# A change to a kernel

A Trainium2 kernel in raw Bass. Each change is traced through the code before it is run; then its result is given, and at the end why.

## The inputs

From the reference program:

~~~python
D_MODEL = 1024
BATCH = 1
SEQ = 1024
DEPTH = 1
DEC_BATCH = 8
DEC_SEQ = 1
PAST_LEN = 4096
PAGE_SIZE = 128
N_META = 16
SB_HEADS = 8
SB_HEAD_DIM = 64
SB_WIDTH = SB_HEADS * SB_HEAD_DIM
SB_BLOCK = 128
SB_SCALE = SB_HEAD_DIM ** -0.5
SB_BIAS_INIT = -6.0
HG_HEADS = 4
HG_DK = 128
HG_DV = 128
HG_KW = HG_HEADS * HG_DK
HG_VW = HG_HEADS * HG_DV
HG_CHUNK = 64
HG_SCALE = HG_DK ** -0.5
MIX_WIDTH = SB_WIDTH + HG_VW
IN_WIDTH = 3 * SB_WIDTH + 2 * HG_KW + 2 * HG_VW
SPLITS = (SB_WIDTH, 2 * SB_WIDTH, 3 * SB_WIDTH, 3 * SB_WIDTH + HG_KW,
          3 * SB_WIDTH + 2 * HG_KW, 3 * SB_WIDTH + 2 * HG_KW + HG_VW)
PEER_HEADS = 8
PEER_N_KEYS = 128
PEER_N_EXPERTS = PEER_N_KEYS * PEER_N_KEYS
PEER_QDIM = 256
PEER_HALF = PEER_QDIM // 2
PEER_TOPK = 16
PEER_BLOCK = 128
DN_ALPHA = (2.0 * DEPTH) ** 0.25
DN_BETA = (8.0 * DEPTH) ** -0.25
EPS = 1e-5
kernel_name = 'hymba_sb_hgrn2_peer_step'
F32 = jnp.float32
~~~

The reference program's inputs, by name, type and shape:

~~~text
x_prompt: float32 [1, 1024, 1024]
x_sample: float32 [8, 1, 1024]
cache_k: float32 [1, 320, 128, 8, 64]
cache_v: float32 [1, 320, 128, 8, 64]
state_hgrn: float32 [1, 8, 4, 128, 128]
page_table: int32 [8, 32]
meta_tokens: float32 [16, 1024]
emb_ln_g: float32 [1024]
emb_ln_b: float32 [1024]
w_in: float32 [1, 1024, 3584]
sb_bias: float32 [1, 8]
lb_param: float32 [2, 512]
sb_norm_g: float32 [1, 512]
hg_norm_g: float32 [1, 512]
w_out: float32 [1, 1024, 1024]
ln1_g: float32 [1, 1024]
ln1_b: float32 [1, 1024]
w_pq: float32 [1, 1024, 2048]
peer_sub_keys: float32 [1, 8, 2, 128, 128]
peer_u: float32 [1, 16384, 1024]
peer_v: float32 [1, 16384, 1024]
ln2_g: float32 [1, 1024]
ln2_b: float32 [1, 1024]
~~~

## The kernel

This version passes the check below. Parts that the changes do not touch are left out, as marked.

~~~python
import concourse.bass as bass
from concourse import mybir
from contextlib import ExitStack, contextmanager
F32 = mybir.dt.float32
I32 = mybir.dt.int32
U32 = mybir.dt.uint32
ALU = mybir.AluOpType
ACT = mybir.ActivationFunctionType
AX = mybir.AxisListType
P = 128
D = 1024
SEQ, N_META, N_SAMPLE = 1024, 16, 8
N_PROMPT = N_META + SEQ
SAMPLE0 = N_PROMPT
N_ROWS = SAMPLE0 + N_SAMPLE
NB = -(-N_ROWS // P)
ROWS = NB * P
MIX_ROWS = N_META + NB * P
SB_HEADS, SB_DIM = 8, 64
# ... lines 20 to 24 left out
DC = D // P
# ... lines 26 to 29 left out
PEER_HEADS, N_KEYS, TOPK, HALF = 8, 128, 16, 128
# ... lines 31 to 35 left out
def stage_semaphores(nc, prefix):
    mine = []
    def sem(name):
        mine.append(nc.alloc_semaphore(name=prefix + name))
        return mine[-1]
# ... lines 41 to 49 left out
def normalise(nc, dve, out, x, mean, rstd, gain, shift):
    nc.vector.tensor_scalar(out, x, mean, rstd, ALU.subtract, ALU.mult)
# ... lines 52 to 70 left out
def identity_matrix(nc, pool, m):
    nc.gpsimd.memset(m, 0.0)
    pool.drain()
    nc.gpsimd.affine_select(out=m, in_=m, compare_op=ALU.not_equal, fill=1.0, base=0,
                            pattern=[[-1, m.shape[1]]], channel_multiplier=1)
# ... lines 76 to 84 left out
RUN = 8
GROUP_PAGES = P * RUN // PAGE
GROUPS = PAGES // GROUP_PAGES
# ... lines 88 to 113 left out
def project_and_decode(nc, io, scr):
    w_in = io["w_in"][0].rearrange("(c p) n -> p c n", p=P)
    xp, xs, meta = io["x_prompt"][0], io["x_sample"].rearrange("b t d -> (b t) d"), io["meta_tokens"]
    xn_scr, proj, o_sb = scr["xn"], scr["proj"], scr["o_sb"]
    pages = {kv: io["cache_" + kv][0].rearrange("n (r k) h d -> (n r) (k h d)", k=RUN) for kv in "kv"}
    W, NW, NS, R, XR = W_COLS, len(COL_ORDER), N_SAMPLE, KV_TILES, 3
# ... lines 120 to 122 left out
    last = N_PROMPT - (NB - 1) * P
# ... lines 124 to 126 left out
    early = COL_ORDER.index(I_HG)
# ... lines 128 to 135 left out
    for i, c0 in enumerate(COL_ORDER):
# ... lines 137 to 146 left out
    item_of = lambda n: PAIR_ITEMS * (f_groups + q_groups).index(units[n][1]) % (2 * PAIR_ITEMS) + 3 * units[n][2] + units[n][3]
# ... lines 148 to 153 left out
    KEY_I = COL_ORDER.index(K_SB)
# ... lines 155 to 160 left out
    I_STORED = [(STAGED.index(i) % 2, 16 * (STAGED.index(i) // 2 + 1)) for i, c0 in enumerate(COL_ORDER) if I_HG <= c0 < I_HG + HG_WIDTH]
# ... lines 162 to 168 left out
    tile_k = lambda s, g: GATHERS.index(("k", s, g))
    tile_v = lambda s, g: GATHERS.index(("v", s, g))
    with ExitStack() as ctx:
        sb = lambda n, s, d=F32: ctx.enter_context(nc.sbuf_tensor("pd_" + n, s, d))
        pb = lambda n, s: ctx.enter_context(nc.psum_tensor("pd_" + n, s, F32))
        sem = ctx.enter_context(stage_semaphores(nc, "pd_"))
        x_all = sb("x", [P, XR * D])
        x = [x_all[:, u * D:(u + 1) * D] for u in range(XR)]
# ... lines 177 to 188 left out
        gain, shift = gates[:, 0:D], gates[:, D:2 * D]
        page = gates[:, 2 * D:2 * D + NC * GROUP_PAGES].bitcast(I32)
        own = gates[:, 2 * D + NC * GROUP_PAGES:2 * D + 2 * NC * GROUP_PAGES].rearrange("p (c j) -> p c j", j=GROUP_PAGES)
# ... lines 192 to 205 left out
        var, rstd, n_t, n_bits = sb("var", [P, 1]), sb("rstd", [P, 1]), sb("n_t", [P, 1]), sb("n_bits", [P, 1], U32)
        kv = [sb(f"kv{n}", [P, RW]) for n in range(R)]
        zero = kv[R - 1][:, 0:D]
# ... lines 209 to 212 left out
        shape = [P, GROUPS, SB_HEADS, RUN]
        z = [sb(f"z{j}", shape) for j in range(2)]
        ez, soft, scan, keep, xe = (sb(n, shape) for n in ("ez", "soft", "scan", "keep", "xe"))
        wt = [sb(f"wt{j}", shape) for j in range(2)]
        later, after = sb("later", [P, GROUPS, SB_HEADS]), sb("after", [P, GROUPS, SB_HEADS])
# ... lines 218 to 244 left out
        def _(sp):
            def load_x(p):
# ... lines 247 to 255 left out
                else:
                    sp.wait_ge(pad_ready, 1)
                    sp.dma_start(x[u][0:last, :], xp[SEQ - last:SEQ, :]).then_inc(x_loaded[u], 16)
                    sp.dma_start(x[u][last:last + NS, :], xs).then_inc(x_loaded[u], 16)
# ... lines 260 to 396 left out
        def _(act):
            act.preload_act_table_set("natural_log_exp_and_others")
            flat = lambda t: t[:, :, :, :].rearrange("p g h k -> p (g h k)")
            def turned(p):
                b = order[p]
                for h in range(2):
                    act.wait_ge(t_ready[h], p + 1)
                    nc.scalar.copy(xnT[:, 4 * h:4 * h + 4, b * P:(b + 1) * P],
# ... lines 405 to 419 left out
            def projected(n):
                kind, i, a, r = units[n]
                j = i % 2
                if n == evicts_from[i] and i in STAGED[4:6]:
                    act.wait_ge(factors_ready, PAIR_ITEMS * (STAGED.index(i) - 3))
                if n == evicts_from[i] and i in STAGED[2:]:
                    act.wait_ge(stage_stored[j], 16 * (STAGED.index(i) // 2))
# ... lines 427 to 432 left out
                elif kind == "f":
# ... lines 434 to 441 left out
                    act.sem_inc(sig_ready, 1)
# ... lines 443 to 456 left out
                elif kind == "sample":
                    nc.scalar.copy(q_rows[:, a * W:(a + 1) * W], ps[n % NPS][0:NS, 0:W]).then_inc(ps_used, 1)
# ... lines 459 to 461 left out
                else:
                    nc.scalar.copy(stage[j][:, a, :], ps[n % NPS][:, 0:W]).then_inc(ps_used, 1)
# ... lines 464 to 473 left out
            def turned_keys(m):
# ... lines 475 to 482 left out
                nc.scalar.copy(keysT[:, :, b * P:(b + 1) * P], ps_t[h][:, 0:2 * P].rearrange("p (c t) -> p c t", c=2)).then_inc(kT_used[h], 1)
# ... lines 484 to 500 left out
            for n in range(N_UNIT + LATE):
# ... lines 502 to 509 left out
                if n - 1 in key_units:
                    turned_keys(key_units.index(n - 1))
# ... lines 512 to 516 left out
        def _(pe):
# ... lines 518 to 569 left out
            def values(s, g):
# ... lines 571 to 581 left out
                if g == GROUPS - 1:
                    pe.drain().then_inc(o_ready, 1)
                    pe.sem_inc(v_done, 1)
# ... lines 585 to 601 left out
            def state_outputs(b):
# ... lines 603 to 610 left out
                if b == NS - 1:
                    pe.sem_inc(o_s_ready, 1)
            pe.wait_ge(consts, 1)
            done = 0
            for n in range(N_UNIT + LATE):
# ... lines 616 to 620 left out
                if n - 1 in key_units:
                    turn_keys(key_units.index(n - 1))
# ... lines 623 to 634 left out
        def _(dve):
            flat = lambda t: t[:, :, :, :].rearrange("p g h k -> p (g h k)")
            def embed(b):
# ... lines 638 to 642 left out
                inverse_root(nc, dve, rstd[:, :], var[:, :], n_t[:, :], n_bits[:, :])
                nc.vector.scalar_tensor_tensor(out=x[u][:, :], in0=x[u][:, :], scalar=mv[:, 0:1], in1=gain, op0=ALU.subtract, op1=ALU.mult)
                dve.drain()
                nc.vector.scalar_tensor_tensor(out=x[u][:, :], in0=x[u][:, :], scalar=rstd[:, :], in1=shift, op0=ALU.mult, op1=ALU.add)
                dve.drain().then_inc(xn_ready, 1)
            def find_rows():
# ... lines 649 to 660 left out
                nc.vector.tensor_copy(bias[:, :, :, :], bias8[:, :].rearrange("p (g h k) -> p g h k", g=1, k=1).broadcast_to(shape))
# ... lines 662 to 851 left out
SECOND = 32
PAIR_ROWS = SECOND + CHUNK
N_PAIR = N_CHUNK // 2
SECOND = 32
PAIR_ROWS = SECOND + CHUNK
R_TILES = 13
FB = SEQ // P
SAMPLE_BLOCK = FB
MIX_GROUPS = ((0,), (1, 2), (3, 4, 5), (6, 7, SAMPLE_BLOCK))
# ... lines 861 to 866 stand in the diff
def front_steps():
    scale, score, attend = {}, {}, {}
    attention = {1: (7, 10), 2: (29, 9)}
    plan = {1: (0, 3, 2), 2: (17, 21, 1), 3: (38, 42, 1)}
    for a, (first, steps) in attention.items():
        slots = range(-ATT_LEAD, len(attention_tiles(a)) + ATT_TRAIL)
        each = -(-len(slots) // steps)
        for n, t in enumerate(slots):
            attend.setdefault(first + n // each, []).append((a, t))
    for g, (scale_from, score_from, per_step) in plan.items():
        for i, b in enumerate(MIX_GROUPS[g]):
            scale[scale_from + i] = b
        for hd in range(PEER_HEADS):
            score.setdefault(score_from + hd // per_step, []).append((g, hd))
    mix = {k + 1: b for k, b in scale.items()}
    turn = {k + 2: b for k, b in scale.items()}
    return scale, mix, turn, score, attend
ATT_LEAD, ATT_TRAIL = 3, 3
HEAD_SLOTS, HEAD_PAIRS = 8, 15
def head_slots():
    slots = list(range(-ATT_LEAD, len(attention_tiles(0)) + ATT_TRAIL))
    rest, places = slots[HEAD_SLOTS:], 2 * HEAD_PAIRS
    cut = [rest[n * len(rest) // places:(n + 1) * len(rest) // places] for n in range(places)]
# ... lines 890 to 892 left out
def attention_tiles(g):
    top = attention_blocks(g)[-1]
    return [(pair, kb, s) for pair in range(SB_HEADS // 2) for kb in range(top, -2, -1) for s in range(2)]
def stream(nc, io, scr):
    o_sb, o_hg, proj, xn_scr, h_scr, score, tail = (scr[n] for n in ("o_sb", "o_hg", "proj", "xn", "h", "score", "tail"))
    u_rows, v_rows = io["peer_u"][0], io["peer_v"][0]
    K, H, NS, R = TOPK, PEER_HEADS, N_SAMPLE, R_TILES
    SCALE, MIX, TURN, SCORE, ATTEND = front_steps()
    TILES = [attention_tiles(g) for g in range(len(ATT_GROUPS))]
    TILE0 = [sum(len(t) for t in TILES[:g]) for g in range(len(ATT_GROUPS))]
    ATT_OF = {b: a for a, blocks in enumerate(ATT_GROUPS) for b in blocks}
    ATT_OF[SAMPLE_BLOCK] = len(ATT_GROUPS) - 1
    scored_ahead = lambda a: sum(ATT_OF[blocks[0]] < a for blocks in MIX_GROUPS)
    att_cols = lambda g: P * len(attention_blocks(g))
    PAIRS = SB_HEADS // 2
    LOAD_PAIR = {}
    for k, slots in ATTEND.items():
        for g, t in slots:
            per_pair = len(TILES[g]) // PAIRS
            if t >= 0 and t % per_pair == 0 and t // per_pair + 2 < PAIRS:
                LOAD_PAIR.setdefault(max(x for x in ATTEND if (g, t + per_pair - 2) in ATTEND[x]), []).append((g, t // per_pair + 2))
    for g in range(1, len(ATT_GROUPS)):
        LOAD_PAIR[min(x for x in ATTEND if ATTEND[x][0][0] == g) - 1] = [(g, 0), (g, 1)]
    SEEN_AT = 3 * SB_DIM
    GROUP_OF = {b: (g, i) for g, blocks in enumerate(MIX_GROUPS) for i, b in enumerate(blocks)}
    tokens = lambda b: NS if b == SAMPLE_BLOCK else P
    group_tokens = lambda g: sum(tokens(b) for b in MIX_GROUPS[g])
# ... lines 920 to 925 stand in the diff
    row_sv = lambda s: 32 * SAMPLE_AFTER + K + H + s
    read_at = {H * b + H + 1: b for b in range(FB - 1) if H * (b + 1) != SAMPLE_AFTER}
    read_at[SAMPLE_AFTER + 1] = SAMPLE_BLOCK
    FIRST_SLOTS, WITHIN_SLOTS, OUTPUT_SLOTS = head_slots()
    FREE = [k not in ATTEND and k not in MIX for k in range(STEPS)]
    H_COPY = [k for k in range(STEPS) if FREE[k] and (k % H == 0 or not FREE[k - 1])]
    copies_upto = lambda k: sum(c <= k for c in H_COPY)
    mixes_before = lambda k: 1 + sum(x < k for x in MIX)
    tiles_before = lambda k: TILE0[1] + sum(0 <= t < len(TILES[g]) for x in ATTEND if x < k for g, t in ATTEND[x])
# ... lines 935 to 937 left out
    with ExitStack() as ctx:
        sb = lambda n, s, d=F32: ctx.enter_context(nc.sbuf_tensor("st_" + n, s, d))
        pb = lambda n, s: ctx.enter_context(nc.psum_tensor("st_" + n, s, F32))
        sem = ctx.enter_context(stage_semaphores(nc, "st_"))
        ring = sb("rows", [P, R * D])
        rows = [ring[:, n * D:(n + 1) * D] for n in range(R)]
        w_out = sb("w_out", [P, DC, D])
        keysT = sb("keysT", [P, 2 * H, N_KEYS + 1])
        gain1, shift1, gain2, shift2 = (sb(n, [P, D]) for n in ("gain1", "shift1", "gain2", "shift2"))
# ... lines 947 to 962 left out
        def carve(n, width):
            c0 = carved["n"]
            carved["n"] = c0 + n * width
            assert carved["n"] <= (R - 2) * D
# ... lines 967 to 989 left out
        xn = sb("xn", [P, D])
        sums, inv_n, rms = sb("sums", [P, 5]), sb("inv_n", [P, 5]), sb("rms", [P, 5])
        m, mT = sb("m", [P, D]), sb("mT", [P, DC, P])
        hst = sb("hst", [P, D])
        one = sb("one", [P, 1])
        sc_out = [sb(f"sc_out{j}", [P, SCW]) for j in range(3)]
        q_stat = sb("q_stat", [P, 3, 2, H, 2])
        q_rstd = [sb(f"q_rstd{j}", [P, 3, H, 2]) for j in range(2)]
# ... lines 998 to 1001 left out
        var, rstd, n_t, n_bits = sb("var", [P, 8]), sb("rstd", [P, 8]), sb("n_t", [P, 8]), sb("n_bits", [P, 8], U32)
        h = [sb(f"h{j}", [P, D]) for j in range(2)]
        y = sb("y", [P, D])
# ... lines 1005 to 1010 left out
        sc = [sb(f"sc{j}", [P, SCW]) for j in range(2)]
        rest = sb("rest", [P, 2 * N_KEYS])
        top, top_i, top_f = sb("top", [P, 2, K]), sb("top_i", [P, 2, K], U32), sb("top_f", [P, 2, K])
        cand, best_i = sb("cand", [P, K, K]), sb("best_i", [P, K], U32)
        best, neg_best = [sb(f"best{j}", [P, K]) for j in range(2)], [sb(f"neg_best{j}", [P, 1]) for j in range(2)]
        part_i, part_f = sb("part_i", [P, 2, K], U32), sb("part_f", [P, 2, K])
        pick, expert_f = sb("pick", [P, 2, K, K]), sb("expert_f", [P, 2, K])
        expert = [sb(f"expert{j}", [P, K], I32) for j in range(4)]
        soft, e_sum = [sb(f"soft{j}", [P, K]) for j in range(3)], [sb(f"e_sum{j}", [P, 1]) for j in range(3)]
        e_inv = sb("e_inv", [P, 1])
        act_in = [sb(f"act_in{j}", [P, K]) for j in range(2)]
        s_soft, s_sum, s_expert = sb("s_soft", [P, K]), sb("s_sum", [P, 1]), sb("s_expert", [P, K])
        te_f, te, tg = sb("te_f", [P, H]), sb("te", [P, H], I32), sb("tg", [P, H])
# ... lines 1024 to 1029 stand in the diff
        ps_q = [pb(f"ps_q{p}", [P, 512]) for p in range(2)]
        hg_ps_kv, hg_ps_ko, hg_ps_a = ps_y[:, 0:512], ps_y[:, 512:1024], ps_s
        ident_ready, masks_ready = sem("ident_ready"), sem("masks_ready")
        consts, keys_loaded, norms_loaded, w_out_loaded = sem("consts"), sem("keys_loaded"), sem("norms_loaded"), sem("w_out_loaded")
        keys_centred, keys_ready, w_out_ready = sem("keys_centred"), sem("keys_ready"), sem("w_out_ready")
        in_loaded, in_used, xn_loaded, xn_used = sem("in_loaded"), sem("in_used"), sem("xn_loaded"), sem("xn_used")
        sq_ready, m_ready, mT_ready, mix_ready = sem("sq_ready"), sem("m_ready"), sem("mT_ready"), sem("mix_ready")
        mix_read, m_turned, h_ready, h_turned, hT_ready = sem("mix_read"), sem("m_turned"), sem("h_ready"), sem("h_turned"), sem("hT_ready")
        t_ready, t_used = sem("t_ready"), sem("t_used")
        w_loaded, w_used = [sem(f"w_loaded{j}") for j in range(2)], sem("w_used")
        q_ready, qT_ready = [sem(f"q_ready{p}") for p in range(2)], [sem(f"qT_ready{p}") for p in range(2)]
        qT_used, s_ready, s_used = sem("qT_used"), sem("s_ready"), sem("s_used")
        stat_ready = sem("stat_ready")
        score_stored = [sem(f"score_stored{hd}") for hd in range(H)]
        h_copied = sem("h_copied")
        hg_zeroed, hg_consts, decay_loaded, state_out, rows_out = (sem(n) for n in ("hg_zeroed", "hg_consts", "decay_loaded", "state_out", "rows_out"))
        step_loaded, scaled_ready, k_turned, kn_ready = [sem(f"step_loaded{u}") for u in range(4)], sem("scaled_ready"), sem("k_turned"), sem("kn_ready")
        a_ready, mask_ready, kv_ready, S_ready = sem("a_ready"), sem("mask_ready"), sem("kv_ready"), sem("S_ready")
# ... lines 1048 to 1053 stand in the diff
        diag_ready, ev_ready = sem("diag_ready"), sem("ev_ready")
        spread_ready, spread_read = sem("spread_ready"), sem("spread_read")
        v_done, y_read, y_ready, y_stored = sem("v_done"), sem("y_read"), sem("y_ready"), sem("y_stored")
        tail_ready, tail_stored, tail_loaded, te_ready = sem("tail_ready"), sem("tail_stored"), sem("tail_loaded"), sem("te_ready")
        first_loaded = [sem(f"first_loaded{pc}") for pc in range(PAIRS)]
        pair_loaded, pair_done, bias_loaded = [sem(f"pair_loaded{j}") for j in range(2)], sem("pair_done"), sem("bias_loaded")
        logits_ready, z_ready, log_ready, soft_ready = (sem(n) for n in ("logits_ready", "z_ready", "log_ready", "soft_ready"))
        run_ready, x_ready, wt_ready, soft_used, wt_used = (sem(n) for n in ("run_ready", "x_ready", "wt_ready", "soft_used", "wt_used"))
        o_ready, o_read, o_stored, att_done = sem("o_ready"), sem("o_read"), [sem(f"o_stored{p}") for p in range(PAIRS)], sem("att_done")
        t_dots, t_gelu, t_diag_ready, t_done = sem("t_dots"), sem("t_gelu"), sem("t_diag_ready"), sem("t_done")
        block = ctx.enter_context(nc.Block())
        @block.sync
        def _(sp):
            count = {"stores": 0}
# ... lines 1068 to 1070 left out
                    sp.wait_ge(in_used, b)
                last_pair = min((r0 + P - 1) // (2 * C), N_PAIR - 1)
                for u in range(2):
                    sp.wait_ge(hg_stored[u], 32 * ((last_pair - u) // 2 + 1))
                sp.dma_start(in_hg[:, :], o_hg[r0:r0 + P, :]).then_inc(in_loaded, 16)
                sp.dma_start(gate[:, :], proj[r0:r0 + P, G_HG:G_HG + HG_WIDTH]).then_inc(in_loaded, 16)
                for pair in range(PAIRS):
                    sp.wait_ge(o_stored[pair], 16 * (ATT_OF[b] + 1))
                sp.dma_start(in_sb[:, :], o_sb[r0:r0 + P, :]).then_inc(in_loaded, 16)
            def load_xn(b):
# ... lines 1081 to 1086 stand in the diff
                if hd == 0:
                    sp.wait_ge(att_done, ATT_OF[MIX_GROUPS[g][0]] + 1)
                if n >= 2:
                    sp.wait_ge(w_used, n - 1)
                sp.dma_start(w_pq[n % 2].rearrange("p a c n -> p (a c n)"), io["w_pq_heads"][hd]).then_inc(w_loaded[n % 2], 16)
            def load_pair(g, pair):
                pc, blocks = PAIRS * g + pair, attention_blocks(g)
                nb, j, c0 = blocks[-1] + 1, pc % 2, pair * P
                if pair < 2 and g > 0:
                    sp.wait_ge(qT_used, H * scored_ahead(g))
# ... lines 1097 to 1099 left out
                end, r0 = N_META + nb * P, N_META + blocks[0] * P
                sp.dma_start(kT_t[j][:, k0:k0 + end], scr["kT"][pair, :, 0:end]).then_inc(loaded, 16)
                sp.dma_start(queries_of(pc)[:, 0:att_cols(g)], scr["qT"][pair, :, r0:r0 + att_cols(g)]).then_inc(loaded, 16)
                sp.dma_start(v_t[j][0:N_META, b0, :], proj[0:N_META, V_SB + c0:V_SB + c0 + P]).then_inc(loaded, 16)
                sp.dma_start(v_t[j][:, b0 + 1:b0 + nb + 1, :], proj[N_META:end, V_SB + c0:V_SB + c0 + P].rearrange("(b p) c -> p b c", p=P)).then_inc(loaded, 16)
            def store_h(b):
                sp.wait_ge(h_ready, b + 1)
                sp.dma_start(h_scr[b * P:(b + 1) * P, :], hst[:, :]).then_inc(h_stored, 16)
                count["stores"] += 1
            def load_h(b):
                sp.wait_ge(h_stored, 16 * count["stores"])
                if b >= 2:
# ... lines 1112 to 1128 stand in the diff
                    sp.dma_start(io["y_sample"], y[0:NS, :]).then_inc(y_stored, 16)
                else:
                    sp.dma_start(io["y_prompt"][b * P:(b + 1) * P, :], y[:, :]).then_inc(y_stored, 16)
            def spread_sample():
                sp.wait_ge(tail_ready, 1)
                sp.dma_start(tail[0], s_expert[0:H * NS, :]).then_inc(tail_stored, 16)
                sp.dma_start(tail[1], s_soft[0:H * NS, :]).then_inc(tail_stored, 16)
                sp.wait_ge(tail_stored, 32)
            def load_tail(part):
# ... lines 1138 to 1142 left out
                sp.wait_ge(h_stored, 16 * count["stores"])
                for k in slots:
                    sp.dma_start(h_rep[k * NS:(k + 1) * NS, :], h_scr[SAMPLE_BLOCK * P:SAMPLE_BLOCK * P + NS, :]).then_inc(tail_loaded, 16)
# ... lines 1146 to 1173 left out
            sp.dma_start(w_out[:, :, :], io["w_out"][0].rearrange("(c p) n -> p c n", p=P)).then_inc(w_out_loaded, 16)
# ... lines 1175 to 1196 left out
            for k in range(STEPS):
                if k + 2 < STEPS:
                    load_scores(k + 2)
                if k % H == H - 1 and k + 1 < STEPS:
# ... lines 1201 to 1215 left out
                elif k == SAMPLE_AFTER + 2:
                    store_y(SAMPLE_AFTER // H, SAMPLE_BLOCK)
# ... lines 1218 to 1228 left out
        def _(pool):
# ... lines 1230 to 1233 left out
            pool.sem_inc(hg_zeroed, 1)
# ... lines 1235 to 1309 left out
            for k in range(STEPS):
                pool.wait_ge(e_ready, k + 1)
                for s in range(K):
                    gather(row_u(k, s), u_rows, expert[k % 4][:, s:s + 1])
                if k > 0:
                    gather_values(k - 1)
                if k == SAMPLE_AFTER:
                    pool.wait_ge(te_ready, 1)
                    for s in range(H):
                        gather(row_su(s), u_rows, te[:, s:s + 1])
                    for s in range(H):
                        gather(row_sv(s), v_rows, te[:, s:s + 1])
# ... lines 1322 to 1328 stand in the diff
                act.wait_ge(t_ready, n + 1)
                nc.scalar.copy(dst, ps_t[:, :].rearrange("p (c t) -> p c t", c=4)).then_inc(t_used, 1)
                turns["n"] = n + 1
            def measure(b):
                act.wait_ge(in_loaded, 48 * (b + 1))
                nc.scalar.activation(squares, in_sb[:, :], ACT.Square, accum_out=sums[:, 0:1])
                act.drain()
                for n in range(HG_HEADS):
                    c = slice(n * HG_D, (n + 1) * HG_D)
                    nc.scalar.activation(squares[:, c], in_hg[:, c], ACT.Square, accum_out=sums[:, n + 1:n + 2])
                nc.scalar.activation(gate[:, :], gate[:, :], ACT.Silu)
                act.drain().then_inc(sq_ready, 1)
            def copy_mT(b):
                for j in range(2):
                    turned(mT[:, 4 * j:4 * j + 4, :])
                act.drain().then_inc(mT_ready, 1)
            def copy_hT(b):
                i, n = GROUP_OF[b][1], tokens(b)
                for j in range(2):
                    t = turns["n"]
                    act.wait_ge(t_ready, t + 1)
                    nc.scalar.copy(hT[:, 4 * j:4 * j + 4, i * P:i * P + n],
                                   ps_t[:, :].rearrange("p (c t) -> p c t", c=4)[:, :, 0:n]).then_inc(t_used, 1)
                    turns["n"] = t + 1
                act.drain().then_inc(hT_ready, 1)
            def copy_scores(g, hd):
                q, N = g * H + hd, group_tokens(g)
                for p in range(2):
                    act.wait_ge(q_ready[p], q + 1)
                    if q > 0:
                        act.wait_ge(qT_used, q)
                    nc.scalar.copy(qT[:, p, 0:N], ps_q[p][:, 0:N])
# ... lines 1361 to 1377 stand in the diff
                lo = max(kb - attention_blocks(g)[0], 0) * P
                return TILE0[g] + n, N_META if kb < 0 else P, lo, att_cols(g), 2 * pair + s
            def attend(g, t):
                NT = len(TILES[g])
                per_pair = NT // PAIRS
                if t >= 3 and (t - 3) % per_pair == per_pair - 1:
                    pair, nq = (t - 3) // per_pair, att_cols(g) // P
                    pc, r0 = PAIRS * g + pair, N_META + attention_blocks(g)[0] * P
                    act.wait_ge(o_ready, pc + 1)
                    if pc >= 2:
                        act.wait_ge(o_stored[(pc - 2) % PAIRS], 16 * ((pc - 2) // PAIRS + 1))
                    for s in range(2):
                        nc.scalar.copy(o_nat[pc % 2][:, 0:nq, s * SB_DIM:(s + 1) * SB_DIM],
# ... lines 1391 to 1414 left out
            def exps(k):
                r, j = route_no(k), k % 3
# ... lines 1417 to 1419 left out
            def copy_h(k):
# ... lines 1421 to 1426 left out
                for n in range(2):
                    nc.scalar.copy(ps_m[:, n * 512:(n + 1) * 512], h[b % 2][:, n * 512:(n + 1) * 512])
# ... lines 1429 to 1435 left out
            def natural_keys(c):
# ... lines 1437 to 1440 left out
                nc.scalar.copy(hg_kn[j], hg_ps_ko[0:R2, :]).then_inc(kn_ready, 1)
            def chunk_rows(c):
# ... lines 1443 to 1445 left out
                nc.scalar.copy(hg_o[c % 2], hg_ps_ko[0:R2, :]).then_inc(hg_read, 1)
# ... lines 1447 to 1458 left out
            def turned_keys(n):
                act.wait_ge(t_ready, n + 1)
                src = ps_t[:, :].rearrange("p (n k) -> p n k", n=4)
                nc.scalar.copy(keysT[:, 4 * n:4 * n + 4:2, 0:N_KEYS], src[:, 0:4:2, :])
                nc.scalar.copy(keysT[:, 4 * n + 1:4 * n + 4:2, 1:N_KEYS + 1], src[:, 1:4:2, :])
                act.drain().then_inc(t_used, 1)
                turns["n"] = n + 1
# ... lines 1466 to 1473 left out
            act.sem_inc(keys_ready, 1)
# ... lines 1475 to 1491 left out
            for k in range(STEPS):
# ... lines 1493 to 1507 left out
                if k + 2 < STEPS:
# ... lines 1509 to 1513 left out
                if k == SAMPLE_ROUTE_STEP:
                    r = SAMPLE_ROUTE_NO
# ... lines 1516 to 1523 left out
        def _(pe):
            turns = {"n": 0}
# ... lines 1526 to 1529 left out
            def turn_four(src, c0):
                n = turns["n"]
# ... lines 1532 to 1537 left out
                turns["n"] = n + 1
                return ins
            def mix(b):
# ... lines 1541 to 1551 left out
                for n in range(2):
                    for c in range(DC):
                        ins = nc.tensor.matmul(ps_m[:, n * 512:(n + 1) * 512], mT[:, c, :], w_out[:, c, n * 512:(n + 1) * 512],
# ... lines 1555 to 1557 left out
            def warm(count):
                for _ in range(count):
                    nc.tensor.matmul(ps_q[0][:, :], ident[:, :], w_out[:, 0, 0:512], start=True, stop=True, skip_group_check=True)
            def attend(g, t):
                NT, per_pair = len(TILES[g]), len(TILES[g]) // PAIRS
                W, b0, top = att_cols(g), attention_blocks(g)[0], attention_blocks(g)[-1]
                if t == -ATT_LEAD:
                    if turns["n"] > 0:
                        pe.wait_ge(t_used, turns["n"])
# ... lines 1567 to 1574 left out
                if 0 <= t - 2 < NT:
# ... lines 1576 to 1578 left out
                    if kb == top and s == 0 and pc > 0:
                        pe.wait_ge(o_read, pc)
                    for q in range(lo // P, W // P):
                        ins = nc.tensor.matmul(ps_t[:, SEEN_AT * s + q * SB_DIM:SEEN_AT * s + (q + 1) * SB_DIM], wt_t[T % 3][0:nk, q * P:(q + 1) * P],
                                               v_t[pc % 2][0:nk, rows_at(pc) + kb + 1, d0:d0 + SB_DIM], start=(kb == top and s == 0), stop=True, skip_group_check=True)
                    ins.then_inc(wt_used, 1)
                    if kb < 0 and s == 1:
                        pe.drain().then_inc(o_ready, 1)
                        pe.sem_inc(pair_done, 1)
                        outputs["n"] = pc + 1
                if 0 <= t + 3 < NT:
                    T, pc, kb, s, nk, lo = place(t + 3)
                    d0, c0, q_of = s * SB_DIM, keys_at(pc) + (0 if kb < 0 else N_META + kb * P), queries_of(pc)
                    if kb == top and s == 0:
# ... lines 1593 to 1605 left out
                if 0 <= t < NT:
                    T, pc, kb, s, nk, lo = place(t)
                    pe.wait_ge(soft_ready, T + 1)
                    if kb == top and pc > 0:
                        pe.wait_ge(x_ready, T if s == 0 else T - 1)
                    nc.tensor.matmul(ps_m[0:nk, s * 512 + lo:s * 512 + W], incl[0:nk, 0:nk], soft_t[T % 4][0:nk, lo:W], start=(kb == top), stop=True,
# ... lines 1612 to 1622 left out
            def turn(b):
                pe.wait_ge(h_ready, b + 1)
                turn_four(hst, 0).then_inc(t_ready, 1)
                turn_four(hst, 4).then_inc(t_ready, 1)
                pe.drain().then_inc(h_turned, 1)
            def score_head(g, hd):
                q, N = g * H + hd, group_tokens(g)
                pe.wait_ge(hT_ready, stores_upto(g))
# ... lines 1631 to 1641 left out
                for i, b in enumerate(MIX_GROUPS[g]):
                    n, t0, W = tokens(b), i * P, N_KEYS + 1
# ... lines 1644 to 1647 left out
                    for p in range(2):
                        nc.tensor.matmul(ps_s[0:n, p * W:(p + 1) * W], qT[:, p, t0:t0 + n], keysT[:, 2 * hd + p, :], start=True, stop=True)
                        ins = nc.tensor.matmul(ps_s[0:n, 2 * W + p:2 * W + p + 1], sq[:, p, t0:t0 + n], one[:, :], start=True, stop=True)
                    ins.then_inc(s_ready, 1)
                    scored["n"] += 1
                pe.drain().then_inc(qT_used, 1)
            def spread_both(k):
                n = spreads["n"]
                first, last = (0 if k + 1 < STEPS else K), (2 * K if k >= 0 else K)
                pe.wait_ge(s_used, scored["n"])
                pe.wait_ge(e_ready, min(k + 2, STEPS))
# ... lines 1659 to 1661 left out
                for j in range(QS):
                    ins = nc.tensor.matmul(ps_s[:, 2 * K * j + first:2 * K * j + last], pick_tokens[:, j, :], both[k % 2][:, first:last], start=True, stop=True)
# ... lines 1664 to 1772 left out
            for k in range(STEPS):
# ... lines 1774 to 1789 left out
            values(STEPS - 1)
        @block.vector
        def _(dve):
            def scale(b):
# ... lines 1794 to 1807 left out
                dve.sem_inc(in_used, 1)
            def layer_norm(x, n, gain, shift):
# ... lines 1810 to 1812 left out
                inverse_root(nc, dve, rstd[0:n, 0:1], var[0:n, 0:1], n_t[0:n, 0:1], n_bits[0:n, 0:1])
                nc.vector.scalar_tensor_tensor(out=x, in0=x, scalar=mv[0:n, 0:1], in1=gain, op0=ALU.subtract, op1=ALU.mult)
                dve.drain()
                return nc.vector.scalar_tensor_tensor(out=x, in0=x, scalar=rstd[0:n, 0:1], in1=shift, op0=ALU.mult, op1=ALU.add)
            def first_norm(b):
                dve.wait_ge(xn_loaded, 16 * (b + 1))
                dve.wait_ge(mix_ready, b + 1)
                if b > 0:
                    dve.wait_ge(h_turned, b)
                    dve.wait_ge(h_stored, 16 * b)
                nc.vector.scalar_tensor_tensor(out=hst[:, :], in0=xn[:, :], scalar=DN_ALPHA, in1=ps_m[:, :], op0=ALU.mult, op1=ALU.add)
                dve.drain()
                dve.sem_inc(mix_read, 1)
                dve.sem_inc(xn_used, 1)
                layer_norm(hst[:, :], P, gain1[:, :], shift1[:, :])
                dve.drain().then_inc(h_ready, 1)
            def query_norms(g, heads):
                nb, h0, h1 = len(MIX_GROUPS[g]), heads[0], heads[-1] + 1
                cut = lambda t: t[:, 0:nb, h0:h1, :]
                dve.wait_ge(stat_ready, g * H + h1)
                s1, s2 = q_stat[:, 0:nb, 0, h0:h1, :], q_stat[:, 0:nb, 1, h0:h1, :]
                nc.vector.tensor_scalar(cut(q_mean), s1, 1.0 / HALF, None, ALU.mult)
# ... lines 1835 to 1837 left out
                nc.vector.scalar_tensor_tensor(out=cut(q_var), in0=s2, scalar=1.0 / HALF, in1=cut(q_mean), op0=ALU.mult, op1=ALU.subtract)
                dve.drain()
                nc.vector.tensor_scalar(cut(q_var), cut(q_var), 0.0, EPS, ALU.max, ALU.add)
                dve.drain()
                inverse_root(nc, dve, cut(q_rstd[g % 2]), cut(q_var), cut(q_t), cut(q_bits))
            def top16(vals, idx, x, tmp):
                nc.vector.max(vals[:, 0:8], x)
                dve.drain()
                nc.vector.max_index(idx[:, 0:8], vals[:, 0:8], x)
                nc.vector.match_replace(tmp, vals[:, 0:8], x, LOWEST)
                dve.drain()
# ... lines 1849 to 1862 stand in the diff
                nc.vector.tensor_tensor(cand[0:n, :, :], top[0:n, 0, :].unsqueeze(2).broadcast_to(bc),
                                        top[0:n, 1, :].unsqueeze(1).broadcast_to(bc), ALU.add)
                if r >= 2:
                    dve.wait_ge(exp_ready, r - 1)
                dve.drain()
                top16(best[r % 2][0:n, :], best_i[0:n, :], cand[0:n, :, :].rearrange("p a b -> p (a b)"), rest[0:n, :])
                nc.vector.tensor_scalar(neg_best[r % 2][0:n, :], best[r % 2][0:n, 0:1], -1.0, None, ALU.mult)
                dve.drain().then_inc(best_ready, 1)
                nc.vector.tensor_scalar(part_i[0:n, 0, :], best_i[0:n, :], 4, None, ALU.logical_shift_right)
                nc.vector.tensor_scalar(part_i[0:n, 1, :], best_i[0:n, :], K - 1, None, ALU.bitwise_and)
                dve.drain()
                nc.vector.tensor_copy(part_f[0:n, :, :], part_i[0:n, :, :])
                dve.drain()
                bc2 = [n, 2, K, K]
                nc.vector.tensor_tensor(pick[0:n, :, :, :], part_f[0:n, :, :].unsqueeze(3).broadcast_to(bc2),
                                        iota16[0:n, :].unsqueeze(1).unsqueeze(1).broadcast_to(bc2), ALU.is_equal)
                dve.drain()
                nc.vector.tensor_tensor(pick[0:n, :, :, :], pick[0:n, :, :, :], top_f[0:n, :, :].unsqueeze(2).broadcast_to(bc2), ALU.mult)
                dve.drain()
# ... lines 1882 to 1894 stand in the diff
                                               op0=ALU.mult, op1=ALU.add)
                dve.drain()
                nc.vector.tensor_copy(expert[k % 4][:, :], both[(k + 1) % 2][:, 0:K])
                dve.drain().then_inc(e_ready, 1)
            def value_inputs(k):
                x0, x1 = (0 if k + 1 < STEPS else QS), (2 * QS if k >= 0 else QS)
                part = ps_s[:, 0:2 * K * QS].rearrange("p (j x r) -> p j x r", j=QS, r=QS)[:, :, x0:x1, :]
                dve.wait_ge(spread_ready, k + 2)
                nc.vector.tensor_tensor(spread[:, :, x0:x1, :], part,
                                        own_slot[:, :].unsqueeze(1).unsqueeze(1).broadcast_to([P, QS, x1 - x0, QS]), ALU.mult)
                dve.drain().then_inc(spread_read, 1)
                nc.vector.tensor_reduce(own_both[:, :, x0:x1], spread[:, :, x0:x1, :], AX.X, ALU.add)
                dve.drain()
                if k >= 0:
                    if k >= 2:
                        dve.wait_ge(v_done, k - 1)
                    nc.vector.tensor_tensor(diag[k % 2][:, :, :].rearrange("p (j x) t -> p j x t", j=QS),
                                            own_token[:, :].unsqueeze(1).unsqueeze(1).broadcast_to([P, QS, QS, QUAD]),
                                            own_both[:, :, QS:2 * QS].unsqueeze(3).broadcast_to([P, QS, QS, QUAD]), ALU.mult)
                    dve.drain().then_inc(diag_ready, 1)
                if k + 1 < STEPS:
# ... lines 1916 to 1925 stand in the diff
                nc.vector.tensor_tensor(rstd[0:n, 0:2], rstd[0:n, 0:2], rstd[0:n, 0:2], ALU.mult)
                dve.drain()
                nc.vector.scalar_tensor_tensor(out=v, in0=s2, scalar=1.0 / HALF, in1=rstd[0:n, 0:2], op0=ALU.mult, op1=ALU.subtract)
                dve.drain()
# ... lines 1930 to 1937 stand in the diff
            def sample_gates():
                n = H * NS
                dve.wait_ge(exp_ready, SAMPLE_ROUTE_NO + 1)
                nc.vector.reciprocal(s_sum[0:n, :], s_sum[0:n, :])
                dve.drain()
                nc.vector.tensor_scalar(s_soft[0:n, :], s_soft[0:n, :], s_sum[0:n, :], None, ALU.mult)
                dve.drain().then_inc(tail_ready, 1)
            def dot(n, hb, out):
                dve.wait_ge(row_loaded[n % R], 16 * (n // R + 1))
# ... lines 1947 to 1984 left out
            def weights(k):
                dve.wait_ge(exp_ready, route_no(k) + 1)
# ... lines 1987 to 1992 left out
            def read_sums(n, b):
                if n > 0:
                    dve.wait_ge(y_stored, 16 * n)
                if b == SAMPLE_BLOCK:
# ... lines 1997 to 1999 left out
                else:
# ... lines 2001 to 2003 left out
                    dve.sem_inc(h_used, 1)
            def second_norm(b):
                n = tokens(b)
# ... lines 2007 to 2033 left out
            def scale_w_out(c):
                dve.wait_ge(w_out_loaded, 32)
                nc.vector.tensor_scalar(w_out[:, c, :], w_out[:, c, :], mix_gain[:, c:c + 1], None, ALU.mult)
# ... lines 2037 to 2055 left out
            dve.sem_inc(w_out_ready, 1)
# ... lines 2057 to 2075 left out
            for k in range(STEPS):
                dots(k)
                if k + 2 < STEPS:
# ... lines 2079 to 2082 left out
                if k + 2 < STEPS and GROUP_OF[b][0] > 0 and GROUP_OF[b][1] == 0:
                    query_norms(GROUP_OF[b][0], (hd,))
                if k + 2 < STEPS:
# ... lines 2086 to 2113 left out
            value_inputs(STEPS - 1)
# ... lines 2115 to 2121 left out
_OUTS = [("y_prompt", (1, SEQ, D)), ("y_sample", (N_SAMPLE, 1, D)),
# ... lines 2123 to 2126 left out
_VIEWS = {"k_prompt": (N_PROMPT, SB_WIDTH), "v_prompt": (N_PROMPT, SB_WIDTH), "k_sample": (N_SAMPLE, SB_WIDTH),
          "v_sample": (N_SAMPLE, SB_WIDTH), "y_prompt": (SEQ, D), "y_sample": (N_SAMPLE, D),
          "s_prompt": (HG_HEADS, HG_D, HG_D), "s_sample": (N_SAMPLE, HG_HEADS, HG_D, HG_D)}
_SCRATCH = [("xn", (MIX_ROWS, D)), ("proj", (MIX_ROWS, IN_WIDTH)), ("o_sb", (MIX_ROWS, SB_WIDTH)),
            ("o_hg", (MIX_ROWS, HG_WIDTH)), ("h", (NB * P, D)), ("score", (NB * PEER_HEADS, P, SCW)),
            ("factors", (HG_HEADS, P, N_CHUNK * 4 * CHUNK)), ("decay", (P, N_CHUNK * HG_HEADS)), ("qT", (SB_HEADS // 2, P, ROWS)), ("kT", (SB_HEADS // 2, P, ROWS)), ("o_heads", (N_SAMPLE * SB_HEADS, SB_WIDTH)), ("tail", (2, PEER_HEADS * N_SAMPLE, TOPK))]
_KIND = "Internal"
def kernel(**inputs):
# ... lines 2135 to 2140 left out
    for name, a in inputs.items():
        a = _np.ascontiguousarray(a)
        arrays[f"in_{name}"] = a
        io[name] = nc.dram_tensor(f"in_{name}", a.shape, _mybir.dt.from_np(a.dtype), kind="ExternalInput").ap()
# ... lines 2145 to 2148 left out
    for name, a in laid_out.items():
        a = _np.ascontiguousarray(a)
        arrays[f"in_{name}"] = a
        io[name] = nc.dram_tensor(f"in_{name}", a.shape, _mybir.dt.from_np(a.dtype), kind="ExternalInput").ap()
    for name, shape in _OUTS:
        io[name] = nc.dram_tensor(f"out_{name}", _VIEWS[name], _mybir.dt.float32, kind="ExternalOutput").ap()
    for name, shape in _SCRATCH:
        scr[name] = nc.dram_tensor(f"scr_{name}", shape, _mybir.dt.float32, kind=_KIND).ap()
    hybrid_step(nc, io, scr)
    r = _run(nc, [arrays], core_ids=[0])
    return tuple(_np.reshape(r.results[0][f"out_{name}"], shape) for name, shape in _OUTS)
~~~

## The check

Each version is built for the chip and then run in the instruction-level simulator with its race detector on. The run must end, and the outputs must be finite and agree with the reference within bounds. A version can fail by a data race, a semaphore race, a deadlock, NaN or inf, wrong values, a read of memory that it has not written, or a refusal by the build. The simulator fills memory that was never written with NaN and refuses most reads of bytes that still belong to an earlier tile. The race detector takes semaphore waits and drains, with what follows from them, as order. Queue order serves between TensorE's matmuls and transposes, except in the row-tile case below; on another engine it does not order a compute instruction's write after an earlier compute instruction's read, whatever the distance. It also counts as data races, when nothing orders them, two engines on one PSUM bank and 32-partition quadrant, reads included; two matmuls from different row tiles of one tiling mode into one bank and quadrant; and two Pool instructions in which different Q7 cores both read or both write the same 16 partitions, the cores being counted from each operand's start partition. A wait on an engine's compute instruction covers its earlier compute instructions. Most reads of SBUF or PSUM bytes last written under another tensor's name are refused, padding included.

## Change 1, to the kernel above

~~~diff
--- before.py
+++ after.py
@@ -861,6 +861,7 @@
 ATT_GROUPS = ((0, 1, 2), (3, 4, 5), (6, 7))
 STEPS = FB * PEER_HEADS
 SAMPLE_AFTER = 7 * PEER_HEADS
+KEPT_BLOCKS = (1, 3, 4, 6, 7)
 SAMPLE_ROUTE_STEP = 50
 QUAD, QS = 32, 4
 SCW = 2 * N_KEYS + 4
@@ -920,6 +921,10 @@
     stores_upto = lambda g: sum(len(MIX_GROUPS[x]) for x in range(g + 1))
     route_no = lambda k: k if k <= SAMPLE_ROUTE_STEP + 2 else k + 1
     SAMPLE_ROUTE_NO = SAMPLE_ROUTE_STEP + 3
+    KEPT = [(b, hd) for blocks in MIX_GROUPS for hd in range(H) for b in blocks if b in KEPT_BLOCKS]
+    KEPT_READ = [(b, hd) for b in KEPT_BLOCKS for hd in range(H)]
+    LOADED = [k for k in range(STEPS) if k // H not in KEPT_BLOCKS]
+    loads_upto = lambda g: sum(b not in KEPT_BLOCKS for x in range(g + 1) for b in MIX_GROUPS[x])
     row_u = lambda k, s: (32 * k - K if k > 0 else 0) + (2 * H if k > SAMPLE_AFTER else 0) + s
     row_v = lambda k, s: (32 * k + 2 * K if k + 1 < STEPS else 32 * k + K) + (2 * H if k >= SAMPLE_AFTER else 0) + s
     row_su = lambda s: 32 * SAMPLE_AFTER + K + s
@@ -1024,6 +1029,12 @@
         t_act, t_weight, t_diag = sb("t_act", [P, H]), sb("t_weight", [P, H]), sb("t_diag", [P, H, NS])
         own = sb("own", [P, NS])
         h_rep = m
+        mT_flat, w_flat = mT[:, :, :].rearrange("p c t -> p (c t)"), w_out[:, :, :].rearrange("p c n -> p (c n)")
+        homes = {1: (m, mT_flat), 3: (m, mT_flat), 4: (xn, hst), 6: (w_flat[:, 0:D], w_flat[:, D:2 * D]), 7: (w_flat[:, 2 * D:3 * D], w_flat[:, 3 * D:4 * D])}
+        XN_HOLDS = 4
+        def kept_at(b, hd):
+            c0 = hd % 4 * 2 * N_KEYS
+            return homes[b][hd // 4][:, c0:c0 + 2 * N_KEYS]
         keys = [rows[R - 2], rows[R - 1]]
         ps_y, ps_m = pb("ps_y", [P, D]), pb("ps_m", [P, D])
         ps_t, ps_s = pb("ps_t", [P, 512]), pb("ps_s", [P, 512])
@@ -1048,6 +1059,7 @@
         hg_ready, hg_read, hg_stored = sem("hg_ready"), sem("hg_read"), [sem(f"hg_stored{u}") for u in range(2)]
         h_stored, h_loaded, h_used = sem("h_stored"), [sem(f"h_loaded{j}") for j in range(2)], sem("h_used")
         sc_loaded, sc_used = [sem(f"sc_loaded{j}") for j in range(2)], sem("sc_used")
+        scores_kept, kept_read = sem("scores_kept"), sem("kept_read")
         best_ready, exp_ready, e_ready = sem("best_ready"), sem("exp_ready"), sem("e_ready")
         row_loaded, row_used = [sem(f"row_loaded{n}") for n in range(R)], [sem(f"row_used{n}") for n in range(R)]
         dots_ready, gelu_ready, weight_ready = sem("dots_ready"), sem("gelu_ready"), sem("weight_ready")
@@ -1081,6 +1093,8 @@
                 r0 = b * P + N_META
                 if b > 0:
                     sp.wait_ge(xn_used, b)
+                if b > XN_HOLDS:
+                    sp.wait_ge(kept_read, KEPT_READ.index((XN_HOLDS, H - 1)) + 1)
                 sp.dma_start(xn[:, :], xn_scr[r0:r0 + P, :]).then_inc(xn_loaded, 16)
             def load_w_pq(g, hd):
                 n = g * H + hd
@@ -1112,17 +1126,20 @@
                     sp.wait_ge(h_used, b - 1)
                 sp.dma_start(h[b % 2][:, :], h_scr[b * P:(b + 1) * P, :]).then_inc(h_loaded[b % 2], 16)
             def load_scores(k):
-                b, hd, r = k // H, k % H, route_no(k)
-                if r >= 2:
-                    sp.wait_ge(sc_used, r - 1)
-                sp.wait_ge(score_stored[hd], 16 * stores_upto(GROUP_OF[b][0]))
-                sp.dma_start(sc[r % 2][:, :], score[k]).then_inc(sc_loaded[r % 2], 16)
+                b, hd = k // H, k % H
+                if b in KEPT_BLOCKS:
+                    return
+                n = LOADED.index(k)
+                if n >= 2:
+                    sp.wait_ge(sc_used, n - 1)
+                sp.wait_ge(score_stored[hd], 16 * loads_upto(GROUP_OF[b][0]))
+                sp.dma_start(sc[n % 2][:, :], score[k]).then_inc(sc_loaded[n % 2], 16)
             def load_sample_scores():
-                r = SAMPLE_ROUTE_NO
-                sp.wait_ge(sc_used, r - 1)
+                n = len(LOADED)
+                sp.wait_ge(sc_used, n - 1)
                 for hd in range(H):
-                    sp.wait_ge(score_stored[hd], 16 * stores_upto(3))
-                    sp.dma_start(sc[r % 2][hd * NS:(hd + 1) * NS, :], score[SAMPLE_BLOCK * H + hd, 0:NS, :]).then_inc(sc_loaded[r % 2], 16)
+                    sp.wait_ge(score_stored[hd], 16 * loads_upto(3))
+                    sp.dma_start(sc[n % 2][hd * NS:(hd + 1) * NS, :], score[SAMPLE_BLOCK * H + hd, 0:NS, :]).then_inc(sc_loaded[n % 2], 16)
             def store_y(n, b):
                 sp.wait_ge(y_ready, n + 1)
                 if b == SAMPLE_BLOCK:
@@ -1322,7 +1339,7 @@
             gather_values(STEPS - 1)
         @block.scalar
         def _(act):
-            turns = {"n": 0}
+            turns = {"n": 0, "s": 0}
             stores = []
             def turned(dst):
                 n = turns["n"]
@@ -1361,17 +1378,27 @@
                     nc.scalar.activation(sq[:, p, 0:N], ps_q[p][:, 0:N], ACT.Square)
                     act.drain().then_inc(qT_ready[p], 1)
                 for i, b in enumerate(MIX_GROUPS[g]):
-                    st, n = len(stores), tokens(b)
-                    act.wait_ge(s_ready, st + 1)
-                    if st >= 3:
-                        old_g, old_hd = stores[st - 3]
-                        act.wait_ge(score_stored[old_hd], 16 * stores_upto(old_g) if (g, hd) != (old_g, old_hd) else 0)
-                    nc.scalar.copy(sc_out[st % 3][0:n, :], ps_s[0:n, 0:SCW])
+                    st, n, kept = len(stores), tokens(b), b in KEPT_BLOCKS
+                    turns["s"] += 1
+                    act.wait_ge(s_ready, turns["s"])
+                    if kept:
+                        if homes[b][hd // 4] is hst:
+                            act.wait_ge(h_stored, 16 * stores_upto(g))
+                        nc.scalar.copy(kept_at(b, hd).rearrange("p (a k) -> p a k", a=2),
+                                       ps_s[:, 0:SCW].rearrange("p (a k) -> p a k", a=2)[:, :, 0:N_KEYS])
+                    else:
+                        if st >= 3:
+                            old_g, old_hd = stores[st - 3]
+                            act.wait_ge(score_stored[old_hd], 16 * loads_upto(old_g))
+                        nc.scalar.copy(sc_out[st % 3][0:n, :], ps_s[0:n, 0:SCW])
                     nc.scalar.copy(q_stat[0:n, i, :, hd, :],
                                    ps_s[0:n, N_KEYS:N_KEYS + 2 * 130].rearrange("p (a b) -> p a b", a=2)[:, :, 0:2])
                     act.drain().then_inc(s_used, 1)
-                    act.dma_start(score[b * H + hd, 0:n, :], sc_out[st % 3][0:n, :]).then_inc(score_stored[hd], 16)
-                    stores.append((g, hd))
+                    if kept:
+                        act.sem_inc(scores_kept, 1)
+                    else:
+                        act.dma_start(score[b * H + hd, 0:n, :], sc_out[st % 3][0:n, :]).then_inc(score_stored[hd], 16)
+                        stores.append((g, hd))
                 act.sem_inc(stat_ready, 1)
             def tile_of(g, n):
                 pair, kb, s = TILES[g][n]
@@ -1849,14 +1876,16 @@
                 nc.vector.max(vals[:, 8:16], tmp)
                 dve.drain()
                 nc.vector.max_index(idx[:, 8:16], vals[:, 8:16], tmp)
-            def top_keys(r, n, p):
-                c0 = p * (N_KEYS + 2)
-                top16(top[0:n, p, :], top_i[0:n, p, :], sc[r % 2][0:n, c0:c0 + N_KEYS], rest[0:n, 0:N_KEYS])
-                dve.drain()
-            def choose(r, n, rstd_of):
+            def top_keys(scores, n, p):
+                c0 = p * (scores.shape[1] // 2)
+                top16(top[0:n, p, :], top_i[0:n, p, :], scores[0:n, c0:c0 + N_KEYS], rest[0:n, 0:N_KEYS])
+                dve.drain()
+            def scores_of(k):
+                return kept_at(k // H, k % H) if k // H in KEPT_BLOCKS else sc[LOADED.index(k) % 2]
+            def choose(r, n, scores, read, rstd_of):
                 bc = [n, K, K]
-                top_keys(r, n, 1)
-                dve.sem_inc(sc_used, 1)
+                top_keys(scores, n, 1)
+                dve.sem_inc(read, 1)
                 nc.vector.tensor_tensor(top[0:n, :, :], top[0:n, :, :], rstd_of.unsqueeze(2).broadcast_to([n, 2, K]), ALU.mult)
                 nc.vector.tensor_copy(top_f[0:n, :, :], top_i[0:n, :, :])
                 dve.drain()
@@ -1882,13 +1911,16 @@
                 nc.vector.tensor_reduce(expert_f[0:n, :, :], pick[0:n, :, :, :], AX.X, ALU.add)
                 dve.drain()
             def best_keys(k, p):
-                r = route_no(k)
-                dve.wait_ge(sc_loaded[r % 2], 16 * (r // 2 + 1 + (7 if r > SAMPLE_ROUTE_NO and r % 2 == SAMPLE_ROUTE_NO % 2 else 0)))
-                top_keys(r, P, p)
+                if k // H in KEPT_BLOCKS:
+                    dve.wait_ge(scores_kept, KEPT.index((k // H, k % H)) + 1)
+                else:
+                    n = LOADED.index(k)
+                    dve.wait_ge(sc_loaded[n % 2], 16 * (n // 2 + 1))
+                top_keys(scores_of(k), P, p)
             def route(k):
                 b, hd, r = k // H, k % H, route_no(k)
                 g, i = GROUP_OF[b]
-                choose(r, P, q_rstd[g % 2][:, i, hd, :])
+                choose(r, P, scores_of(k), kept_read if b in KEPT_BLOCKS else sc_used, q_rstd[g % 2][:, i, hd, :])
                 if k >= 4:
                     dve.wait_ge(v_done, k - 3)
                 nc.vector.scalar_tensor_tensor(out=both[(k + 1) % 2][:, 0:K], in0=expert_f[:, 0, :], scalar=float(N_KEYS), in1=expert_f[:, 1, :],
@@ -1916,10 +1948,11 @@
                     nc.vector.tensor_copy(expert_v[(k + 1) % 4][:, :].rearrange("p (j x) -> p j x", j=QS), own_both[:, :, 0:QS])
                     dve.drain().then_inc(ev_ready, 1)
             def route_sample():
-                r, n = SAMPLE_ROUTE_NO, H * NS
-                dve.wait_ge(sc_loaded[r % 2], 16 * (r // 2 + 8))
-                s1 = sc[r % 2][0:n, N_KEYS:N_KEYS + 2]
-                s2 = sc[r % 2][0:n, 2 * N_KEYS + 2:2 * N_KEYS + 4]
+                r, n, last = SAMPLE_ROUTE_NO, H * NS, len(LOADED)
+                scores = sc[last % 2]
+                dve.wait_ge(sc_loaded[last % 2], 16 * (last // 2 + 8))
+                s1 = scores[0:n, N_KEYS:N_KEYS + 2]
+                s2 = scores[0:n, 2 * N_KEYS + 2:2 * N_KEYS + 4]
                 v = var[0:n, 0:2]
                 nc.vector.tensor_scalar(rstd[0:n, 0:2], s1, 1.0 / HALF, None, ALU.mult)
                 dve.drain()
@@ -1930,8 +1963,8 @@
                 nc.vector.tensor_scalar(v, v, 0.0, EPS, ALU.max, ALU.add)
                 dve.drain()
                 inverse_root(nc, dve, rstd[0:n, 2:4], v, n_t[0:n, 0:2], n_bits[0:n, 0:2])
-                top_keys(r, n, 0)
-                choose(r, n, rstd[0:n, 2:4])
+                top_keys(scores, n, 0)
+                choose(r, n, scores, sc_used, rstd[0:n, 2:4])
                 nc.vector.scalar_tensor_tensor(out=s_expert[0:n, :], in0=expert_f[0:n, 0, :], scalar=float(N_KEYS), in1=expert_f[0:n, 1, :],
                                                op0=ALU.mult, op1=ALU.add)
                 dve.drain()
~~~

### Trace

1. Hunks in order.
- `KEPT_BLOCKS = (1, 3, 4, 6, 7)` is new.
- `KEPT`, `KEPT_READ`, `LOADED` and `loads_upto` are new index tables.
- `homes` and `kept_at` place scores in `m`, `mT`, `xn`, `hst` and `w_out`; `XN_HOLDS = 4`.
- Semaphores `scores_kept` and `kept_read` are new.
- `load_xn` gains a wait on `kept_read`.
- `load_scores` and `load_sample_scores` number `sc` slots by `LOADED` and wait on `loads_upto`.
- ACT gets a turn counter `"s"`; `copy_scores` writes kept blocks from `ps_s` to SBUF and stores only the others.
- `top_keys` and `choose` take a score tensor, and `choose` also the semaphore to raise; `best_keys`, `route` and `route_sample` are changed to match.

2. Schedule from `front_steps`. Group 1 (blocks 1, 2): scale at 0 and 1, mix at 1 and 2, turn at 2 and 3, scores at 3 to 6. Group 2 (3, 4, 5): scale 17 to 19, mix 18 to 20, turn 19 to 21, scores 21 to 28. Group 3 (6, 7, 8): scale 38 to 40, mix 39 to 41, turn 40 to 42, scores 42 to 49. Guards of `k + 2 < STEPS` show routing running two steps ahead, so block 1 routes near steps 6 to 13, block 3 near 22 to 29, block 4 near 30 to 37.

3. Do the slot counts of `sc` agree? `LOADED` has k = 0..7, 16..23, 40..47, so 24 entries. Load n = 2 waits `sc_used` 1, meaning n = 0 was read; a middle one, n = 8 (k = 16), waits 7, so n = 6 was read; n = 23 waits 22. The sample load is n = 24 in slot 0 and waits 23, so n = 22 was read. Slot 0 had 12 loads, then 8 sample loads: 16 * 20. `route_sample` waits `16 * (24 // 2 + 8)` = 320. The counts agree.

4. Does `score_stored[hd]` match? Stores per head come from blocks 0, 2, 5 and 8, one per group. `loads_upto` gives 1, 2, 3, 4, so the waits are 16, 32, 48, 64. `sc_out[st % 3]` reuse waits for the store three back: at st = 3, `score_stored[0]` >= 16; at st = 8 it is head 5 of group 0, 16; at the last, st = 31, head 4 of group 3, 64. None names the store about to be issued. Closed by `act.wait_ge(score_stored[old_hd], 16 * loads_upto(old_g))`.

5. Does `scores_kept` name the right event? ACT walks g, then hd, then block. `KEPT` is built in that nesting: (1,0..7), then (3,0),(4,0),(3,1),... For (3,0) the wait is 9, for (4,7) it is 24, for (7,7) it is 40. Each increment follows `act.drain()`. The order holds.

6. Shapes. A kept slice is 256 wide, so `scores.shape[1] // 2` is 128; `sc` is 260 wide, giving 130, the old offset. The ACT copy takes `ps_s` as two runs of 130 cut to 128 and writes [P, 2, 128] fp32 into SBUF. ScalarE may read PSUM and write SBUF. Heads 0..3 occupy columns 0..1023 of the first home, heads 4..7 of the second. In bounds.

7. Do `m` and `mT` for block 1 collide with mixing? Block 2's PE reads of `m` and `mT` precede block 1's score matmuls in the PE queue, and ACT waits on `s_ready`; the check lets a wait cover earlier instructions. Scale of block 3 writes `m` from the vector engine after that engine's own reads and drains near step 13. `mT` is next written by ACT only after `t_ready`, which follows that scale. For block 3 the order is the same after block 5.

8. `hst` for block 4: ACT waits `h_stored` >= 16 * 6 = 96, so block 5's store has read it; PE's turn reads precede `s_ready`. The next writer is `first_norm(6)` on the engine that read the scores. The `w_out` homes are written from step 42, after the last mix matmul at step 41. Callers of `warm`, which reads `w_out[:, 0, 0:512]`, are left out.

9. `xn` for block 4. The new lines are `if b > XN_HOLDS:` and `sp.wait_ge(kept_read, KEPT_READ.index((XN_HOLDS, H - 1)) + 1)`. With `XN_HOLDS = 4`, the index of (4, 7) in `KEPT_READ` is 8 + 8 + 7 = 23, so the wait is for 24. It applies to b = 5, 6, 7, 8. Is b = 5 safe, given that block 5 belongs to the same group as block 4? For b = 0 and b = 4 the wait is absent. For b = 5, sync waits `xn_used` >= 5, then `kept_read` >= 24, before the DMA that raises `xn_loaded` to 96.

10. What raises `kept_read` to 24? `choose` raises it once per kept route, in k order: 8 from block 1, 8 from block 3, 8 from block 4. The 24th is route k = 39. Before it `best_keys(39, ...)` waits `scores_kept` >= 24, the copy of (4, 7) in group 2. Even block 3's first read needs `scores_kept` >= 9, also group 2. So `kept_read` cannot pass 8 until group 2 is scored.

11. What does group 2 scoring need? `score_head` has `pe.wait_ge(hT_ready, stores_upto(g))`; `stores_upto(2)` = 1 + 2 + 3 = 6. The sixth `hT_ready` comes from `copy_hT(5)`, which needs `turn(5)`, which has `pe.wait_ge(h_ready, 6)`. The sixth `h_ready` comes from `first_norm(5)`, whose first line is `dve.wait_ge(xn_loaded, 16 * (b + 1))`, 96. That value needs the DMA of `load_xn(5)`, held at `kept_read` >= 24.

12. Could another line feed that cycle? The callers of `load_xn` are left out, yet `xn_loaded` is counted once per block and `xn_used` waits on b, so block 5 passes through this function with b = 5. The sample rows begin at 8 * 128 + 16 = 1040, equal to `SAMPLE0`, so b is the plain block number. The cycle stands: load of block 5, norm of block 5, group 2 scores, reads of block 4, load of block 5. It depends on no timing.

13. Weighing. Slot arithmetic, kept order and the `m`, `mT`, `hst` homes close on printed waits. The threshold in `load_xn` catches block 5, whose input must arrive before block 4's scores exist. Sync stops there with `kept_read` at most 8, the vector engine stops at `xn_loaded` 96, and PE stops for `hT_ready` 6. A hang on every schedule is forecast, ahead of any possible race elsewhere.

Verdict before the run: it deadlocks (chance of passing: 3 in 100).

### Result

The version deadlocked.

~~~text
DeadlockException: Deadlock detected!
simulate(): machine quiescent with 8 timeline(s) still parked — deadlock:
  Core 0: DVE waits for SP, SP waits for DVE.
  Core 0: DVE is stuck at I-28273 (Max, kernel.py:1871): st_sc_loaded0 (Sem168) is 112 and must be >= 128. SP I-4412 (DMACopy, kernel.py:1136) would add 16, but comes 2 instructions after I-4409, where SP is stuck; 12 more instructions would add to it.
  Core 0: SP is stuck at I-4409 (DMACopy, kernel.py:1098): st_kept_read (Sem172) is 8 and must be >= 24. DVE I-28570 (Drain, just before kernel.py:1889) would add 1, but comes 277 instructions after I-28273, where DVE is stuck; 31 more instructions would add to it.
  Core 0: PL is stuck at I-7662 (RegisterMove, just before kernel.py:1320): st_row_used6 (Sem195) is 50 and must be >= 51. PE I-20579 (Matmult, kernel.py:1704) would add 1, but comes 74 instructions after I-20483, where PE is stuck; 108 more instructions would add to it.
  Core 0: ACT is stuck at I-15118 (Activation, kernel.py:1445): st_best_ready (Sem173) is 22 and must be >= 23. DVE I-28307 (Drain, just before kernel.py:1900) would add 1, but comes 32 instructions after I-28273, where DVE is stuck; 42 more instructions would add to it.
  Core 0: PE is stuck at I-20483 (EventSemaphore, just before kernel.py:1690): st_weight_ready (Sem204) is 20 and must be >= 21. DVE I-28329 (Drain, just before kernel.py:1850) would add 1, but comes 51 instructions after I-28273, where DVE is stuck; 43 mo
~~~

## Trying a fix

Steps 9 to 11 found it: SP is held in `load_xn(5)` with `st_kept_read` at 8 against 24. DVE parks earlier, on `st_sc_loaded0` 112 against 128, for the load of k = 22 behind that DMA. The wait belongs to blocks of later groups than block 4's.

~~~diff
--- before.py
+++ after.py
@@ -1094,5 +1094,5 @@
                 if b > 0:
                     sp.wait_ge(xn_used, b)
-                if b > XN_HOLDS:
+                if GROUP_OF[b][0] > GROUP_OF[XN_HOLDS][0]:
                     sp.wait_ge(kept_read, KEPT_READ.index((XN_HOLDS, H - 1)) + 1)
                 sp.dma_start(xn[:, :], xn_scr[r0:r0 + P, :]).then_inc(xn_loaded, 16)
~~~

Block 5 now loads after `xn_used` 5, so group 2 can be scored; ACT writes `xn` only after the norm of block 5. Blocks 6, 7 and 8 still wait for 24 reads. The risk is the left-out call for block 6: issued near step 20, its wait would hold back the scores of block 2. A call near its scale at step 38 is likely, since route 39 runs at step 37. A race at a home remains possible. Chance of passing: 81 in 100.

The patched version passed the check.

The run confirms that the deadlock is gone and that the left-out call for block 6, at which the forecast guessed, does not hang; the patched version was not run on a chip. The patch cures the fault and gives up no part of the change. The kept threshold of 24 also counts heads 4 to 7, which lie in `hst`; for `xn` a wait for 20 reads would do, at the same line.

## Why change 1 failed

A wait may count only events that can come about without the load it holds. Here the counted reads need scores that `score_head` makes for a whole group at once, so every block of that group must have passed through `xn` first. Before the change `load_xn` waited on `xn_used` alone, and each count there comes from the norm of the block before.

The waits are in the program, so a chip would hang as well; the Trainium skill's page on debugging hangs names unsatisfiable semaphore waits as a cause.

The trace in hindsight. The trace's forecast was right. Steps 9 to 11 decided it. Step 13 is false on where two engines stop. "the vector engine stops at `xn_loaded` 96" should read `sc_loaded0` 128 with 112 present, the wait for k = 22. "PE stops for `hT_ready` 6" should read `weight_ready` 21 with 20 present. The trace missed that SP's in-order queue also holds back the score loads, so the loop closes earlier than its chain. Steps 2, 8 and 12 touched left-out callers. The pass of the patched version bears out the `sc` counts and the homes, for the simulator only.

To carry over. When a buffer gains a second use and its reload gains a wait, check each index that meets the guard, the first above all: if that load's data is needed to produce the values whose reads the wait counts, the wait cannot end. Check also what stands behind that wait on the same in-order queue.
